# A change to a kernel

A Trainium2 kernel in raw Bass. Each change is traced through the code before it is run; then its result is given, and at the end why.

## The inputs

From the reference program:

~~~python
D_MODEL = 1024
BATCH = 1
SEQ = 1024
DEPTH = 2
DEC_BATCH = 8
DEC_SEQ = 4
PAST_LEN = 1024
PAGE_SIZE = 128
N_MIXERS = 2
N_SWA_LAYERS = (DEPTH + 1) // 2
N_MLA_LAYERS = DEPTH // 2
SWA_HEADS = 16
SWA_KV_HEADS = 4
SWA_GROUP = SWA_HEADS // SWA_KV_HEADS
SWA_HEAD_DIM = 64
WINDOW = 128
SWA_BLOCK = WINDOW
MLA_HEADS = 16
MLA_Q_LORA = 384
MLA_KV_LORA = 256
MLA_NOPE = 64
MLA_ROPE = 32
MLA_V = 64
MLA_Q_BLOCK = 128
ROPE_THETA = 10000.0
N_GROUPS = 8
EXPERTS_PER_GROUP = 8
N_EXPERTS = N_GROUPS * EXPERTS_PER_GROUP
TOP_K = 2
D_EXPERT = 256
MOE_BLOCK = 128
RMS_EPS = 1e-6
NEG_INF = -1e30
kernel_name = 'hybrid_swa_mla_hmoe_step'
~~~

The reference program's inputs, by name, type and shape:

~~~text
x_prompt: float32 [1, 1024, 1024]
x_sample: float32 [8, 4, 1024]
cache_swa_k: float32 [1, 8, 128, 4, 64]
cache_swa_v: float32 [1, 8, 128, 4, 64]
cache_mla_latent: float32 [1, 80, 128, 256]
cache_mla_krope: float32 [1, 80, 128, 32]
page_table: int32 [8, 8]
norm_attn: float32 [2, 1024]
norm_ffn: float32 [2, 1024]
norm_final: float32 [1024]
swa_w_qkv: float32 [1, 1024, 1536]
swa_b_qkv: float32 [1, 1536]
swa_sinks: float32 [1, 16]
swa_w_o: float32 [1, 1024, 1024]
swa_b_o: float32 [1, 1024]
mla_w_dqkv: float32 [1, 1024, 672]
mla_norm_q: float32 [1, 384]
mla_norm_kv: float32 [1, 256]
mla_w_uq: float32 [1, 384, 1536]
mla_w_uk: float32 [1, 256, 16, 64]
mla_w_uv: float32 [1, 256, 16, 64]
mla_w_o: float32 [1, 1024, 1024]
moe_w_group: float32 [2, 1024, 8]
moe_b_group: float32 [2, 8]
moe_w_expert: float32 [2, 1024, 64]
moe_b_expert: float32 [2, 64]
moe_w_gate: float32 [2, 64, 1024, 256]
moe_w_up: float32 [2, 64, 1024, 256]
moe_w_down: float32 [2, 64, 256, 1024]
~~~

## The kernel

This version passes the check below. Parts that the changes do not touch are left out, as marked.

~~~python
from contextlib import ExitStack
import numpy as np
import concourse.bass as bass
from concourse import mybir
F32 = mybir.dt.float32
I32 = mybir.dt.int32
ACT = mybir.ActivationFunctionType
ALU = mybir.AluOpType
AX = mybir.AxisListType
P = 128
D = 1024
SEQ = 1024
NB = 8
NT = 4
NS = NB * NT
PT = SEQ // P
TILES = PT + 1
ROWS = TILES * P
KC = D // P
HEADS = 16
KVH = 4
GRP = HEADS // KVH
HD = 64
WIN = 128
QKV = (HEADS + 2 * KVH) * HD
KVW = KVH * HD
QL = 384
KVL = 256
NOPE = 64
ROPE = 32
QD = NOPE + ROPE
DQ = QL + KVL + ROPE
PAGE = 128
PAGES = 8
NG = 8
EPG = 8
NE = NG * EPG
DE = 256
HALF = P // 2
EPAIRS = NE // 2
MAXOV = 32
OVPAIRS = MAXOV // 2
NCOL = EPAIRS + OVPAIRS
RING = 3
EPS = 1e-6
NEG = -1e30
SLOPES = [2.0 ** (-8.0 * h / HEADS) for h in range(1, HEADS + 1)]
PAD_ROW = 4096
def shape_constants():
    q = np.arange(P)[:, None]
    k = np.arange(2 * WIN)[None, :]
    dist = q + WIN - k
    ok = (dist >= 0) & (dist < WIN)
    swap = lambda a: np.roll(a, WIN, axis=1)
    later = np.where(ok, -dist, NEG)
    first = np.where(ok & (k >= WIN), -dist, NEG)
    sb = np.zeros((P, WIN + NT))
    for g in range(KVH):
        for j in range(GRP):
            for t in range(NT):
# ... lines 61 to 67 stand in the diff
    inv = np.power(np.float32(10000.0), -np.arange(ROPE // 2, dtype=np.float32) * np.float32(2.0) / np.float32(ROPE))
    ang = (pos[:, :, None] * inv.astype(np.float32)).astype(np.float32).astype(np.float64)
    rope = np.stack([np.cos(ang), np.sin(ang)], axis=2)
    valid = np.ones((P, TILES))
    valid[NS:, PT] = 0.0
    aid = (np.arange(TILES)[None, :] * P + q) * 2.0 + 1.0
    f = lambda a: np.ascontiguousarray(a, dtype=np.float32)
    return {
        "c_ident": f(np.eye(P)),
        "c_before": f(np.arange(P)[:, None] < np.arange(P)[None, :]),
        "c_iota": f(np.broadcast_to(np.arange(P), (P, P))),
# ... lines 79 to 85 stand in the diff
        "c_rank": f(np.broadcast_to(EPG - np.arange(EPG), (P, EPG))),
    }
def over_tiles(eng, body):
    body(0, 0, False)
    body(1, 1, False)
    with eng.Fori(2, PT - 1, 2) as t:
        body(t, 0, False)
        body(t + 1, 1, False)
    body(PT, 0, True)
def nth(t, s):
    return (t - s + 2) * 8
def wait_if(eng, sem, n):
    if not isinstance(n, int) or n > 0:
        eng.wait_ge(sem, n)
def wait_apart(eng, sem, n, passed):
    eng.wait_ge(sem, n)
    eng.sem_inc(passed, 1)
class Chain:
    def __init__(self, eng, sem, per_tile=0):
        self.eng, self.sem, self.per_tile, self.base, self.n = eng, sem, per_tile, 0, 0
    def tile(self, t):
        self.base, self.n = t * self.per_tile, 0
    def link(self, ins):
        self.n += 1
        ins.then_inc(self.sem, 1)
        self.eng.wait_ge(self.sem, self.base + self.n)
# ... lines 112 to 115 left out
class Phase:
# ... lines 117 to 123 left out
    def sb(self, name, shape, dt=F32):
        return self.stack.enter_context(self.nc.sbuf_tensor(self.tag + name, shape, dt))
    def ps(self, name, shape, dt=F32):
        return self.stack.enter_context(self.nc.psum_tensor(self.tag + name, shape, dt))
    def sem(self, name):
        self.taken.append(self.nc.alloc_semaphore(self.tag + name))
        return self.taken[-1]
    def sems(self, name, n):
        return [self.sem(f"{name}{i}") for i in range(n)]
def setup_phase(nc, io, dram, cst):
    with ExitStack() as stack:
        c = Phase(nc, stack, "s_")
        zeros = c.sb("zeros", [P, 2 * D])
        loaded, zeroed, stored = c.sem("loaded"), c.sem("zeroed"), c.sem("stored")
        block = stack.enter_context(nc.Block())
        @block.sync
        def _(eng):
            names = ["ident", "before", "iota", "causal", "rope", "valid", "aid", "rank"]
# ... lines 142 to 145 left out
        def _(eng):
            eng.wait_ge(zeroed, 1)
            pad = P - NS
            y = dram["expert_rows"].rearrange("(t k) d -> t (k d)", k=2)
            eng.dma_start(y[SEQ + NS:ROWS, :], zeros[0:pad, :]).then_inc(stored, 16)
            eng.dma_start(dram["x0"][NS:P, :], zeros[0:pad, 0:D]).then_inc(stored, 16)
            eng.dma_start(dram["x0"][0:NS, :], io["x_sample"].rearrange("b t d -> (b t) d")).then_inc(stored, 16)
# ... lines 153 to 157 left out
def swa_attention_phase(nc, io, dram, cst, space, outer):
    ident = cst["ident"]
    oT_all = space["oT"]
    PAIRS = HEADS // 2
    NU = PAIRS * PT
    with ExitStack() as stack:
        c = Phase(nc, stack, "a_")
        gain = c.sb("gain", [P, D])
        bias = c.sb("bias", [P, QKV])
# ... lines 167 to 173 left out
        ps_s = c.ps("ps_s", [P, 2, 2, 512])
        ps_p = c.ps("ps_p", [P, 4, P])
        ps_o = c.ps("ps_o", [P, 4, P])
        with ExitStack() as inner:
# ... lines 178 to 190 left out
            pT = c.sb("pT", [P, 2, 2, 2, 2, P])
            nm, den, tmp, esink = (c.sb(n, [P, HEADS]) for n in ("nm", "den", "tmp", "esink"))
            rdw = c.sb("rdw", [P, 2, 8, HD])
            rdB = c.sb("rdB", [P, 2, 4, P])
            w_in, small_in = c.sems("w_in", 3), c.sem("small_in")
            x_in = c.sems("x_in", 2)
            sq_done, ms_done, rms_done, h_done = (c.sem(n) for n in ("sq_done", "ms_done", "rms_done", "h_done"))
            t_made, t_done = c.sem("t_made"), c.sem("t_done")
            qkv_made, q_done, kv_done, klast_done = c.sem("qkv_made"), c.sem("q_done"), c.sem("kv_done"), c.sem("klast_done")
            s_made, s_done, p_done = c.sem("s_made"), c.sem("s_done"), c.sem("p_done")
            pT_made, pT_done, o_made, o_done = (c.sem(n) for n in ("pT_made", "pT_done", "o_made", "o_done"))
            es_in, es_done, rden_done = c.sem("es_in"), c.sem("es_done"), c.sem("rden_done")
            chain, kv_out = c.sem("chain"), c.sem("kv_out")
# ... lines 204 to 214 left out
            def _(eng):
# ... lines 216 to 218 left out
                for n in (2, 0, 1):
                    for k in range(0, KC, 2):
                        cols = slice(512 * n, 512 * n + 512)
                        eng.dma_start(w[:, k:k + 2, cols], wv[:, k:k + 2, cols]).then_inc(w_in[n], 16)
                    if n == 2:
                        eng.dma_start(x[:, 1, :], xp[1]).then_inc(x_in[1], 16)
                for t in range(2, TILES):
                    eng.wait_ge(h_done, t - 1)
                    eng.dma_start(x[:, t % 2, :], xp[t] if t < PT else dram["x0"][:]).then_inc(x_in[t % 2], 16)
# ... lines 228 to 233 left out
            def _(eng):
                eng.dma_start(gain[:], io["norm_attn"][0:1, :].partition_broadcast(P)).then_inc(small_in, 16)
                eng.dma_start(bias[:], io["swa_b_qkv"].partition_broadcast(P)).then_inc(small_in, 16)
                eng.dma_start(sink[:], io["swa_sinks"].partition_broadcast(P)).then_inc(small_in, 16)
                eng.dma_start(dist[:], io["c_swa_dist"]).then_inc(small_in, 16)
# ... lines 239 to 245 left out
                def turned(key, t):
                    eng.wait_ge(t_made, rounds[key, t] + 1)
                    src = ps_t[:].rearrange("p (c j) -> p c j", c=4)
# ... lines 249 to 258 left out
                def exps(m):
# ... lines 260 to 264 left out
                    for j in range(2):
                        hh = 2 * i + j
                        eng.activation(p[:, m % 2, j, :], s[:, m % 2, j, :], ACT.Exp,
                                       bias=nm[:, hh:hh + 1], accum_out=den[:, hh:hh + 1]).then_inc(p_done, 1)
# ... lines 269 to 416 left out
            def _(eng):
# ... lines 418 to 483 left out
                def turn(m):
                    eng.wait_ge(p_done, 2 * m + 2)
                    wait_if(eng, pT_done, m)
                    for j in range(2):
                        for b in range(2):
                            ins = eng.transpose(ps_p[:, 2 * j + b, :], p[:, m % 2, j, WIN * b:WIN * b + WIN], ident[:])
                    ins.then_inc(pT_made, 1)
# ... lines 491 to 549 left out
def swa_sample_attention(nc, io, dram, cst, oT_all, w_o, stack, q, klast, v, sink, ps_t, ps_q, ps_s, ps_p, ps_o):
    ident = cst["ident"]
    NK = WIN + NT
    with ExitStack() as inner:
# ... lines 554 to 557 left out
        bias = c.sb("bias", [P, NK])
# ... lines 559 to 562 left out
        nm, den, es, rden = (c.sb(n, [P, NB]) for n in ("nm", "den", "es", "rden"))
        pT = c.sb("pT", [P, NB, P])
        pnT = c.sb("pnT", [NT, NB, P])
# ... lines 566 to 568 left out
        s_made, s_added, chain, exped = c.sem("s_made"), c.sem("s_added"), c.sem("chain"), c.sem("exped")
        block = inner.enter_context(nc.Block())
        @block.sync
        def _(eng):
# ... lines 573 to 582 left out
            for n in range(2):
                for k in range(0, KC, 2):
                    cols = slice(512 * n, 512 * n + 512)
# ... lines 586 to 589 left out
        def _(eng):
            eng.wait_ge(cleared, 1)
            for g in range(KVH):
                for j in range(GRP):
                    r = 32 * g + NT * j
                    src = io["swa_sinks"][0:1, GRP * g + j:GRP * g + j + 1].partition_broadcast(NT)
# ... lines 596 to 603 left out
        def _(eng):
# ... lines 605 to 611 left out
            for g in range(KVH):
                src = ps_o[0:HD].rearrange("p a j -> p (a j)").rearrange("p (g j b t) -> p g j b t", g=KVH, j=GRP, b=NB)
# ... lines 614 to 616 left out
            src = ps_p[0:HD, 0, :].rearrange("p (g b t) -> p g b t", g=KVH, b=NB)
# ... lines 618 to 645 left out
            for cc in range(HEADS // 2):
                src = ps_o[:].rearrange("p a j -> p (a j)")[:, 0:KC * NS].rearrange("p (g b c t) -> p g c b t", g=KVH, b=NB, c=2)
                eng.tensor_copy(oT_all[:, cc, SEQ:SEQ + NS].rearrange("p (b t) -> p b t", b=NB), src[:, cc // 2, cc % 2]).then_inc(copied, 1)
        @block.tensor
        def _(eng):
# ... lines 651 to 666 left out
            for b in range(NB):
                bank = (ps_s[:, 0, 0, :], ps_s[:, 0, 1, :], ps_s[:, 1, 0, :])[b // 3]
# ... lines 669 to 683 left out
            flat = ps_o[:].rearrange("p a j -> p (a j)")
            for g in range(KVH):
                for b in range(NB):
                    at = (g * NB + b) * 2 * NT
# ... lines 688 to 694 left out
def tail_phase(nc, io, dram, cst, layer, space, lg, gates, loaded):
    ident = cst["ident"]
    T = TILES
    ORDER = [0, PT] + list(range(1, PT))
    oT_all, xr, w_o, misc = space["oT"], space["xr"], space["w_o"], space["misc"]
# ... lines 700 to 704 left out
    with ExitStack() as stack:
# ... lines 706 to 737 left out
        cols = c.sb("cols", [P, 2, EPAIRS])
# ... lines 739 to 754 left out
        w_in, small_in, wiped = c.sems("w_in", 2), c.sem("small_in"), c.sem("wiped")
# ... lines 756 to 762 left out
        (xT_made, xT_done, gu_made, act_done, h_done, hT_made, hT_done, y_made, y0_done, y1_done, ov_in, ov_made, over_done) = (
            c.sem(n) for n in ("xT_made", "xT_done", "gu_made", "act_done", "h_done", "hT_made", "hT_done",
                               "y_made", "y0_done", "y1_done", "ov_in", "ov_made", "over_done"))
# ... lines 766 to 769 left out
        NSMALL = 6 if layer == 0 else 5
# ... lines 771 to 1190 left out
        def _(eng):
# ... lines 1192 to 1259 left out
            def turn(k):
                eng.wait_ge(xg_in[k % 3], 16 * (k // 3) + 16)
                if k:
                    eng.wait_ge(xT_done, k)
                for i in range(KC):
                    ins = eng.transpose(ps_x[:, P * i:P * i + P], xg[:, k % 3, i::KC], ident[:])
                ins.then_inc(xT_made, 1)
# ... lines 1267 to 1337 left out
def mla_projection_phase(nc, io, dram, cst, gates, cT, krT, c_sample, w_uv):
    ident = cst["ident"]
    with ExitStack() as stack:
# ... lines 1341 to 1364 left out
        w_in, wq_in, wv_in, small_in = c.sem("w_in"), c.sem("wq_in"), c.sem("wv_in"), c.sem("small_in")
# ... lines 1366 to 1581 left out
def mla_prompt_phase(nc, io, dram, cst, cT, krT, oT_all, w_uv):
    GROUPS = ((7, 0, 6, 1), (5, 2, 4, 3))
    PLACE = {6: 0, 7: 1, 0: 2, 1: 3, 2: 0, 3: 1, 4: 2, 5: 3}
    UNITS = [(g, n, s) for g in range(2) for n in GROUPS[g] for s in range(2)]
    NU = len(UNITS)
    PAIRS = HEADS // 2
    RD_AT, KEYS_AT = (9, 1), 11
    ident = cst["ident"]
    SC = float(QD) ** -0.5
# ... lines 1591 to 1604 left out
    with ExitStack() as stack:
# ... lines 1606 to 1611 left out
        pT = [c.sb("pT0", [P, 2, 20, P]), c.sb("pT1", [P, 2, 24, P])]
        nm = c.sb("nm", [P, 2, NU])
        den = c.sb("den", [P, 2, 4, 2])
        rden = c.sb("rden", [P, 2, 4, 2])
        rdw = c.sb("rdw", [P, 2, 4, 2, HD])
        rdB = c.sb("rdB", [P, 2, 512])
        ps_s = c.ps("ps_s", [P, 2, SEQ])
        ps_p = c.ps("ps_p", [P, SEQ])
        ps_o = c.ps("ps_o", [P, 2, 512])
        wk_in, rot_in = c.sem("wk_in"), c.sem("rot_in")
        q_in = c.sems("q_in", 2)
        (v_made, v_done, kn_made, kn_done, s_made, nm_done, p_done, pT_made, pT_done, rden_done, rd_made, rd_done, chain) = (
            c.sem(n) for n in ("v_made", "v_done", "kn_made", "kn_done", "s_made", "nm_done", "p_done", "pT_made",
                               "pT_done", "rden_done", "rd_made", "rd_done", "chain"))
        o_made, o_done = c.sems("o_made", 2), c.sems("o_done", 2)
# ... lines 1627 to 1638 left out
        def _(eng):
# ... lines 1640 to 1645 left out
            def exps(m):
# ... lines 1647 to 1653 left out
                eng.activation(p[:, m % 2, 0:width], ps_s[:, m % 2, 0:width], ACT.Exp, bias=nm[:, 1, m % NU:m % NU + 1], scale=SC,
                               accum_out=den[:, g, PLACE[n], s:s + 1]).then_inc(p_done, 1)
# ... lines 1656 to 1662 left out
            def recips_out(r):
# ... lines 1664 to 1666 left out
                eng.copy(rdB[:, r % 2, :], ps_p[:, 0:512]).then_inc(rd_done, 1)
# ... lines 1668 to 1682 left out
        def _(eng):
            ch = Chain(eng, chain)
            def keys_out(cc):
                eng.wait_ge(kn_made, cc + 1)
                eng.tensor_copy(kT[0:NOPE, cc % 2, 1, :], ps_p[NOPE:P, :]).then_inc(kn_done, 1)
            def probs_out(m):
# ... lines 1689 to 1691 left out
                eng.wait_ge(pT_made, m + 1)
                wait_if(eng, o_made[g], m // NU)
                eng.tensor_copy(pT[g][:, s, blocks(n), :], ps_p[:, 0:P * n + P].rearrange("p (t j) -> p t j", j=P)).then_inc(pT_done, 1)
            def recips(r):
                eng.wait_ge(p_done, 8 * r + 8)
                wait_if(eng, rd_made, r - 1)
                ch.link(eng.reciprocal(rden[:, r % 2], den[:, r % 2]))
                eng.tensor_copy(rdw[:, r % 2], rden[:, r % 2].unsqueeze(3).to_broadcast([P, 4, 2, HD])).then_inc(rden_done, 1)
            def rows_out(r):
                cc, g = r // 2, r % 2
                eng.wait_ge(rd_done, r + 1)
                eng.wait_ge(o_made[g], cc + 1)
                if g:
                    eng.tensor_tensor(oT_all[:, cc, 2 * P:6 * P], ps_o[:, 1, :], rdB[:, 1, :], ALU.mult).then_inc(o_done[1], 1)
                else:
                    ch.link(eng.tensor_tensor(oT_all[:, cc, 6 * P:SEQ], ps_o[:, 0, 0:2 * P], rdB[:, 0, 0:2 * P], ALU.mult))
                    eng.tensor_tensor(oT_all[:, cc, 0:2 * P], ps_o[:, 0, 2 * P:], rdB[:, 0, 2 * P:], ALU.mult).then_inc(o_done[0], 1)
            keys_out(0)
            for m in range(NU * PAIRS):
# ... lines 1711 to 1713 left out
                eng.wait_ge(s_made, m + 1)
                ch.link(eng.tensor_tensor(ps_s[:, m % 2, P * n:width], ps_s[:, m % 2, P * n:width], cst["causal"][:], ALU.add))
                ch.link(eng.tensor_reduce(nm[:, 0, u:u + 1], ps_s[:, m % 2, 0:width], AX.X, ALU.max, negate=True))
                eng.tensor_scalar(nm[:, 1, u:u + 1], nm[:, 0, u:u + 1], SC, None, ALU.mult).then_inc(nm_done, 1)
# ... lines 1718 to 1731 left out
        def _(eng):
# ... lines 1733 to 1746 left out
            def scores(m):
# ... lines 1748 to 1752 left out
                if m >= 2:
                    eng.wait_ge(p_done, m - 1)
                for a in range(0, P * (n + 1), 512):
                    b = min(a + 512, P * (n + 1))
                    ins = eng.matmul(ps_s[:, m % 2, a:b], qT[:, cc % 2, s, P * n:P * n + P], kT[:, cc % 2, s, a:b], start=True, stop=True)
                ins.then_inc(s_made, 1)
            def turn(m):
                g, n, s = UNITS[m % NU]
                eng.wait_ge(p_done, m + 1)
                for t in range(n + 1):
                    ins = eng.transpose(ps_p[:, P * t:P * t + P], p[:, m % 2, P * t:P * t + P], ident[:])
                ins.then_inc(pT_made, 1)
            def recips_turn(r):
                eng.wait_ge(rden_done, r + 1)
                for i in range(4):
                    ins = eng.transpose(ps_p[:, P * i:P * i + P], rdw[:, r % 2, i].rearrange("p s d -> p (s d)"), ident[:])
                ins.then_inc(rd_made, 1)
            def values(r, i):
                cc, g = r // 2, r % 2
                if i == 0:
                    eng.wait_ge(pT_done, 8 * r + 8)
                    wait_if(eng, o_done[g], cc)
                steps = products(g)
                t = {0: (0, 1, 2, 4, 5, 6), 1: (0, 1, 2, 3, 4, 5)}[g][i]
                for n, (a, b, at, start, stop) in enumerate(steps[i]):
                    key = t
                    if g == 0:
                        key = a // 2 if a < 16 else (a - 16) // 2
                    for s in range(2):
                        h0 = HD * (2 * cc + s)
                        ins = eng.matmul(ps_o[HD * s:HD * s + HD, g, P * at:P * (at + b - a)], v[:, key, h0:h0 + HD],
                                         pT[g][:, s, a:b, :], start=start, stop=stop)
                if i == 5:
                    ins.then_inc(o_made[g], 1)
# ... lines 1787 to 1792 left out
            for m in range(NU * PAIRS):
# ... lines 1794 to 1799 left out
                    if r >= 0 and u % 8 < 6:
                        values(r, u % 8)
                    if m + 2 < NU * PAIRS:
                        scores(m + 2)
                    if after_keys:
                        eng.wait_ge(kn_done, 2 * cc + 4)
                    if after_rd:
                        eng.wait_ge(rd_done, 2 * cc + 1 if u == RD_AT[0] + 1 else 2 * cc)
                eng.wait_ge(pT_done, m)
                turn(m)
                if not special:
                    if m + 2 < NU * PAIRS:
                        scores(m + 2)
                    if r >= 0 and u % 8 < 6:
                        values(r, u % 8)
                if u == RD_AT[0] or (u == RD_AT[1] and cc):
                    eng.wait_ge(pT_done, m + 1)
                    recips_turn(r)
                if u == KEYS_AT and cc + 1 < PAIRS:
                    eng.wait_ge(pT_done, m + 1)
                    keys(cc + 1)
            eng.wait_ge(pT_done, NU * PAIRS)
            recips_turn(2 * PAIRS - 1)
# ... lines 1823 to 2014 stand in the diff
    with ExitStack() as stack:
        c = Phase(nc, stack, "f_")
        gain = c.sb("gain", [P, D])
        x = c.sb("x", [P, 2, D])
        yr = c.sb("yr", [P, 2, 2, D])
        out = c.sb("out", [P, 2, D])
        junk = c.sb("junk", [P, D])
        ss, ms, rms, rstd = (c.sb(n, [P, 2, 1]) for n in ("ss", "ms", "rms", "rstd"))
        small_in, chain = c.sem("small_in"), c.sem("chain")
        x_in, stored = c.sems("x_in", 2), c.sems("stored", 2)
        x3_done, sq_done, ms_done, rms_done, y_done = (c.sem(n) for n in ("x3_done", "sq_done", "ms_done", "rms_done", "y_done"))
        block = stack.enter_context(nc.Block())
        rows = dram["x_ffn"].rearrange("(t p) d -> t p d", p=P)
        ys = dram["expert_rows"].rearrange("(t p k) d -> t p k d", p=P, k=2)
        prompt = io["o_y_prompt"][0].rearrange("(t p) d -> t p d", p=P)
        @block.sync
        def _(eng):
            def body(t, sl, last):
                wait_if(eng, y_done, t - 1)
                eng.dma_start(x[:, sl, :], rows[t]).then_inc(x_in[sl], 16)
                eng.dma_start(yr[:, sl], ys[t]).then_inc(x_in[sl], 16)
            over_tiles(eng, body)
        @block.scalar
        def _(eng):
            eng.dma_start(gain[:], io["norm_final"].rearrange("(a d) -> a d", a=1).partition_broadcast(P)).then_inc(small_in, 16)
            def body(t, sl, last):
                eng.wait_ge(x3_done, t + 1)
                wait_if(eng, sq_done, t)
                eng.activation(junk[:], x[:, sl, :], ACT.Square, accum_out=ss[:, sl, :]).then_inc(sq_done, 1)
                eng.wait_ge(ms_done, t + 1)
                eng.activation(rms[:, sl, :], ms[:, sl, :], ACT.Sqrt).then_inc(rms_done, 1)
                eng.wait_ge(y_done, t + 1)
                if last:
                    eng.dma_start(io["o_y_sample"].rearrange("b t d -> (b t) d"), out[0:NS, sl, :]).then_inc(stored[sl], 16)
# ... lines 2049 to 2054 left out
        def _(eng):
            ch = Chain(eng, chain, 2)
            eng.wait_ge(small_in, 16)
            def body(t, sl, last):
# ... lines 2059 to 2070 left out
                eng.scalar_tensor_tensor(out=out[:, sl, :], in0=x[:, sl, :], scalar=rstd[:, sl, :], in1=gain[:],
                                         op0=ALU.mult, op1=ALU.mult).then_inc(y_done, 1)
            over_tiles(eng, body)
OUTPUTS = [
    ("o_y_prompt", (1, SEQ, D)), ("o_y_sample", (NB, NT, D)),
    ("o_swa_k_prompt", (1, 1, WIN, KVH, HD)), ("o_swa_v_prompt", (1, 1, WIN, KVH, HD)),
    ("o_swa_k_sample", (1, NB, WIN, KVH, HD)), ("o_swa_v_sample", (1, NB, WIN, KVH, HD)),
    ("o_mla_latent_prompt", (1, 1, SEQ, KVL)), ("o_mla_krope_prompt", (1, 1, SEQ, ROPE)),
    ("o_mla_latent_sample", (1, NB, NT, KVL)), ("o_mla_krope_sample", (1, NB, NT, ROPE)),
]
def reserve_rows(nc, outer, layer):
    right = lambda n, sh: outer.enter_context(nc.sbuf_tensor(n, sh, F32, side="right"))
    return {"oT": right(f"oT_all{layer}", [P, KC, ROWS])}
# ... lines 2084 to 2090 left out
def build(nc, io):
    dram = {
        "x0": nc.dram_tensor("x0", (P, D), F32).ap(),
        "x_attn": nc.dram_tensor("x_attn", (ROWS, D), F32).ap(),
        "x_ffn": nc.dram_tensor("x_ffn", (ROWS, D), F32).ap(),
        "normed": nc.dram_tensor("normed", (ROWS, D), F32).ap(),
        "expert_rows": nc.dram_tensor("expert_rows", (2 * ROWS, D), F32).ap(),
        "q_heads": nc.dram_tensor("q_heads", (HEADS, QD, ROWS), F32).ap(),
        "o_sample": nc.dram_tensor("o_sample", (NB, NT, HEADS, HD), F32).ap(),
    }
    with ExitStack() as stack:
        c = Phase(nc, stack, "")
        cst = {
            "ident": c.sb("ident", [P, P]), "before": c.sb("before", [P, P]), "iota": c.sb("iota", [P, P]),
# ... lines 2105 to 2111 left out
        for layer in range(2):
            with ExitStack() as outer:
# ... lines 2114 to 2116 left out
                else:
                    with ExitStack() as lat:
                        a = lambda n, sh: lat.enter_context(nc.sbuf_tensor(n, sh, F32))
                        cT, krT, c_sample = a("cT", [P, 2, ROWS]), a("krT", [QD, ROWS]), a("c_sample", [NS, KVL])
                        w_uv = a("w_uv", [P, 2, HEADS * HD])
# ... lines 2122 to 2140 left out
    io = {}
    for name, a in arrays.items():
        io[name] = nc.dram_tensor(name, a.shape, mybir.dt.from_np(a.dtype), kind="ExternalInput").ap()
    for name, shape in OUTPUTS:
        io[name] = nc.dram_tensor(name, shape, F32, kind="ExternalOutput").ap()
# ... lines 2146 to 2148 left out
~~~

## The check

Each version is built for the chip and then run in the instruction-level simulator with its race detector on. The run must end, and the outputs must be finite and agree with the reference within bounds. A version can fail by a data race, a semaphore race, a deadlock, NaN or inf, wrong values, a read of memory that it has not written, or a refusal by the build. The simulator fills memory that was never written with NaN and refuses most reads of bytes that still belong to an earlier tile. The race detector takes semaphore waits and drains, with what follows from them, as order. Queue order serves between TensorE's matmuls and transposes, except in the row-tile case below; on another engine it does not order a compute instruction's write after an earlier compute instruction's read, whatever the distance. It also counts as data races, when nothing orders them, two engines on one PSUM bank and 32-partition quadrant, reads included; two matmuls from different row tiles of one tiling mode into one bank and quadrant; and two Pool instructions in which different Q7 cores both read or both write the same 16 partitions, the cores being counted from each operand's start partition. A wait on an engine's compute instruction covers its earlier compute instructions. Most reads of SBUF or PSUM bytes last written under another tensor's name are refused, padding included.

## Change 1, to the kernel above

~~~diff
--- before.py
+++ after.py
@@ -61,7 +61,9 @@
                 dd = WIN + t - np.arange(WIN + NT)
                 sb[32 * g + 4 * j + t] = np.where((dd >= 0) & (dd < WIN), -SLOPES[GRP * g + j] * dd, NEG)
     causal = np.where(np.arange(P)[None, :] <= q, 0.0, NEG)
-    scausal = np.where(np.arange(NT)[None, :] <= (np.arange(HEADS * NT) % NT)[:, None], 0.0, NEG)
+    row, key = np.arange(P)[:, None, None], np.arange(NS)[None, None, :]
+    owner = 2 * np.arange(NB // 2)[None, :, None] + row // (HEADS * NT)
+    smask = np.where((key // NT == owner) & (key % NT <= row % NT), 0.0, NEG)
     pos = np.zeros((TILES, P), np.float32)
     pos[:PT] = np.arange(SEQ).reshape(PT, P)
     pos[PT, :NS] = SEQ + np.arange(NS) % NT
@@ -79,7 +81,7 @@
         "c_swa_dist": f(np.stack([swap(first), later, swap(later)], axis=1)),
         "c_swa_sample_bias": f(sb),
         "c_causal": f(causal),
-        "c_sample_causal": f(scausal),
+        "c_sample_mask": f(smask),
         "c_rope": f(rope.transpose(1, 0, 2, 3)),
         "c_valid": f(valid),
         "c_aid": f(aid),
@@ -1823,192 +1825,232 @@
             for i in range(6):
                 values(2 * PAIRS - 1, i)
 def mla_sample_phase(nc, io, dram, cst, cT, krT, c_sample, oT_all, w_uv):
+    TURNED = 10
+    BY_DVE = (4, 5)
+    BP = NB // 2
     ident = cst["ident"]
     SC = float(QD) ** -0.5
     R = HEADS * NT
+    def scalar_groups(m):
+        return m // TURNED * (TURNED - 2) + len([g for g in range(m % TURNED) if g not in BY_DVE])
+    def vector_groups(m):
+        return m - scalar_groups(m)
     with ExitStack() as stack:
         c = Phase(nc, stack, "g_")
         table = c.sb("table", [1, NB * PAGES], I32)
-        cp = c.sb("cp", [P, 3, PAGES, KVL])
-        rp = c.sb("rp", [P, 3, PAGES, ROPE])
+        cp = c.sb("cp", [P, 4, PAGES, KVL])
+        rp = c.sb("rp", [P, 2, PAGES, QD])
         w_uk = c.sb("w_uk", [P, 2, HEADS * NOPE])
-        w_ukT = c.sb("w_ukT", [NOPE, HEADS, 2, P])
-        qn = c.sb("qn", [NOPE, HEADS, NS])
-        qr = c.sb("qr", [ROPE, HEADS, NS])
-        qrb = c.sb("qrb", [ROPE, NB, HEADS, NT])
-        krn = c.sb("krn", [ROPE, NS])
+        w_ukT = c.sb("w_ukT", [P, HEADS // 2, 2, P])
+        qn = c.sb("qn", [P, HEADS // 2, NS])
+        qr = c.sb("qr", [QD, HEADS, NS])
+        qrb = c.sb("qrb", [QD, NB, HEADS, NT])
         qlat = c.sb("qlat", [P, 2, NB, HEADS, NT])
-        cn = c.sb("cn", [NT, NB, KVL])
         cpT = c.sb("cpT", [P, 2, 2, SEQ])
-        rpT = c.sb("rpT", [ROPE, SEQ])
-        causal = c.sb("causal", [R, NT])
-        p = c.sb("p", [R, SEQ + NT])
-        sn = c.sb("sn", [R, NT])
-        nm, den, rden = (c.sb(n, [R, 3]) for n in ("nm", "den", "rden"))
-        pT = c.sb("pT", [P, PAGES, R])
-        pnT = c.sb("pnT", [NT, R])
-        ol = c.sb("ol", [R, KVL])
+        rpT = c.sb("rpT", [QD, SEQ])
+        mask = c.sb("mask", [P, BP, NS])
+        p = c.sb("p", [P, SEQ + NS])
+        sn = c.sb("sn", [P, NS])
+        nm, den, rden = (c.sb(n, [P, 3]) for n in ("nm", "den", "rden"))
+        pT = c.sb("pT", [P, PAGES, P])
+        pnT = c.sb("pnT", [NS, P])
+        ol = c.sb("ol", [P, KVL])
         olT = c.sb("olT", [P, 2, HEADS, NB, NT])
-        ps_a = c.ps("ps_a", [P, D])
+        ps_a = c.ps("ps_a", [P, 2, 512])
         ps_s = c.ps("ps_s", [P, SEQ])
+        ps_p = c.ps("ps_p", [P, SEQ])
         ps_n = c.ps("ps_n", [P, 512])
-        ps_p = c.ps("ps_p", [P, 512])
         ps_o = c.ps("ps_o", [P, 512])
-        ps_u = c.ps("ps_u", [P, 512])
-        table_in, small_in, page_in = c.sem("table_in"), c.sem("small_in"), c.sems("page_in", 3)
-        (wT_made, wT_done, ql_made, ql_done, cT_made, cT_done, s_made, sn_done, p_done, pT_made, pT_done, o_made, o_done, oT_made,
-         oT_done, y_made, y_done, chain, den_done) = (c.sem(n) for n in (
-             "wT_made", "wT_done", "ql_made", "ql_done", "cT_made", "cT_done", "s_made", "sn_done", "p_done", "pT_made", "pT_done",
-             "o_made", "o_done", "oT_made", "oT_done", "y_made", "y_done", "chain", "den_done"))
+        table_in, small_in, page_in = c.sem("table_in"), c.sem("small_in"), c.sems("page_in", 4)
+        (wT_made, wT0_done, wT1_done, ql_made, ql_done, t_made, tA_done, tD_done, s_made, sn_done, p_done, pT_made, pA_done, pD_done,
+         o_made, o_done, oT_made, oT_done, y_made, y_done, chain, den_done) = (c.sem(n) for n in (
+             "wT_made", "wT0_done", "wT1_done", "ql_made", "ql_done", "t_made", "tA_done", "tD_done", "s_made", "sn_done", "p_done",
+             "pT_made", "pA_done", "pD_done", "o_made", "o_done", "oT_made", "oT_done", "y_made", "y_done", "chain", "den_done"))
+        NSMALL = 6
         block = stack.enter_context(nc.Block())
         @block.sync
         def _(eng):
             eng.dma_start(table[:], io["page_table"].rearrange("b (x n) -> x (b n)", x=1)).then_inc(table_in, 16)
             eng.wait_ge(table_in, 16)
             for b in range(NB):
-                if b >= 3:
-                    eng.wait_ge(o_made, b - 2)
+                if b >= 4:
+                    eng.wait_ge(o_made, (b - 4) // 2 + 1)
                 for n in range(PAGES):
                     i = b * PAGES + n
                     page = eng.value_load(table[0:1, i:i + 1], min_val=0, max_val=io["cache_mla_latent"].shape[1] - 1)
-                    eng.dma_start(cp[:, b % 3, n, :], io["cache_mla_latent"][0][page]).then_inc(page_in[b % 3], 16)
-                    eng.dma_start(rp[:, b % 3, n, :], io["cache_mla_krope"][0][page]).then_inc(page_in[b % 3], 16)
+                    eng.dma_start(cp[:, b % 4, n, :], io["cache_mla_latent"][0][page]).then_inc(page_in[b % 4], 16)
+                    eng.dma_start(rp[:, b // 2 % 2, n, NOPE * (b % 2):NOPE * (b % 2) + ROPE], io["cache_mla_krope"][0][page]).then_inc(page_in[b % 4], 16)
         @block.scalar
         def _(eng):
             eng.dma_start(w_uk[:], io["mla_w_uk"][0].rearrange("(c p) h d -> p c (h d)", p=P)).then_inc(small_in, 16)
-            eng.dma_start(qn[:], dram["q_heads"][:, 0:NOPE, SEQ:SEQ + NS].rearrange("h d r -> d h r")).then_inc(small_in, 16)
-            eng.dma_start(qr[:], dram["q_heads"][:, NOPE:QD, SEQ:SEQ + NS].rearrange("h d r -> d h r")).then_inc(small_in, 16)
-            eng.dma_start(causal[:], io["c_sample_causal"]).then_inc(small_in, 16)
-            eng.dma_start(krn[:], krT[NOPE:QD, SEQ:SEQ + NS]).then_inc(small_in, 16)
-            for b in range(NB):
-                eng.dma_start(cn[:, b, :], c_sample[NT * b:NT * b + NT, :]).then_inc(small_in, 16)
-            def latents_out(b):
-                for k in range(4):
-                    eng.wait_ge(cT_made, 5 * b + k + 1)
-                    eng.copy(cpT[:, b % 2, :, 256 * k:256 * k + 256],
-                             (ps_a[:, 0:512] if k % 2 == 0 else ps_a[:, 512:]).rearrange("p (c j) -> p c j", c=2)).then_inc(cT_done, 1)
-            latents_out(0)
-            for b in range(NB):
-                if b + 1 < NB:
-                    latents_out(b + 1)
-                eng.wait_ge(sn_done, b + 1)
-                if b:
-                    eng.wait_ge(pT_made, b)
-                    eng.wait_ge(den_done, b)
-                eng.activation(p[:, 0:SEQ], ps_s[0:R, :], ACT.Exp, bias=nm[:, 2:3], scale=SC, accum_out=den[:, 0:1]).then_inc(p_done, 1)
+            for s in range(2):
+                eng.dma_start(qn[NOPE * s:NOPE * s + NOPE], dram["q_heads"][s::2, 0:NOPE, SEQ:SEQ + NS].rearrange("h d r -> d h r")).then_inc(small_in, 16)
+                eng.dma_start(qr[NOPE * s:NOPE * s + ROPE], dram["q_heads"][:, NOPE:QD, SEQ:SEQ + NS].rearrange("h d r -> d h r")).then_inc(small_in, 16)
+            eng.dma_start(mask[:], io["c_sample_mask"]).then_inc(small_in, 16)
+            def latents_out(i, groups):
+                for g in groups:
+                    j, k = g // 6, (g - 6 if g >= 6 else g)
+                    eng.wait_ge(t_made, TURNED * i + g + 1)
+                    eng.copy(cpT[:, j, :, 256 * k:256 * k + 256], ps_a[:, g % 2, :].rearrange("p (c j) -> p c j", c=2)).then_inc(tA_done, 1)
+            eng.wait_ge(wT_made, 2)
+            eng.copy(w_ukT[:, 4:8].rearrange("p h c j -> p (h c j)"), ps_p[:]).then_inc(wT1_done, 1)
+            latents_out(0, (0, 1, 2, 3, 6, 7, 8, 9))
+            for i in range(BP):
+                if i + 1 < BP:
+                    latents_out(i + 1, (0, 1, 2, 3))
+                eng.wait_ge(sn_done, i + 1)
+                if i:
+                    eng.wait_ge(pT_made, 2 * i)
+                    eng.wait_ge(den_done, i)
+                eng.activation(p[:, 0:SEQ], ps_s[:], ACT.Exp, bias=nm[:, 2:3], scale=SC, accum_out=den[:, 0:1]).then_inc(p_done, 1)
                 eng.activation(p[:, SEQ:], sn[:], ACT.Exp, bias=nm[:, 2:3], scale=SC, accum_out=den[:, 1:2]).then_inc(p_done, 1)
+                eng.wait_ge(pT_made, 2 * i + 1)
+                wait_if(eng, o_made, i)
+                eng.copy(pT[:, 0:4, :].rearrange("p a r -> p (a r)"), ps_p[:, 0:512]).then_inc(pA_done, 1)
+                if i + 1 < BP:
+                    latents_out(i + 1, (6, 7, 8, 9))
         @block.vector
         def _(eng):
             ch = Chain(eng, chain)
             ch.link(eng.memset(oT_all[:, :, SEQ + NS:], 0.0))
-            eng.wait_ge(small_in, 16 * (5 + NB))
-            ch.link(eng.tensor_copy(qrb[:].rearrange("p b h t -> p h b t"), qr[:].rearrange("p h (b t) -> p h b t", b=NB)))
-            for r in range(4):
-                eng.wait_ge(wT_made, r + 1)
-                eng.tensor_copy(w_ukT[:, 4 * r:4 * r + 4].rearrange("p h c j -> p (h c j)"), ps_a[0:NOPE, :]).then_inc(wT_done, 1)
+            ch.link(eng.memset(rp[:, :, :, ROPE:NOPE], 0.0))
+            eng.wait_ge(wT_made, 1)
+            eng.tensor_copy(w_ukT[:, 0:4].rearrange("p h c j -> p (h c j)"), ps_a[:].rearrange("p a b -> p (a b)")).then_inc(wT0_done, 1)
+            for s in range(2):
+                r = slice(NOPE * s, NOPE * s + ROPE)
+                ch.link(eng.tensor_copy(qrb[r].rearrange("p b h t -> p h b t"), qr[r].rearrange("p h (b t) -> p h b t", b=NB)))
+            eng.wait_ge(ql_made, 1)
             for k in range(2):
-                eng.wait_ge(ql_made, 1)
-                for b in range(NB):
-                    src = ps_s[:, 512 * k:512 * k + 512].rearrange("p (h b t) -> p h b t", h=HEADS, b=NB)[:, :, b, :]
-                    ch.link(eng.tensor_copy(qlat[:, k, b], src))
+                for s in range(2):
+                    src = ps_s[:, 512 * s + 256 * k:512 * s + 256 * k + 256].rearrange("p (c b t) -> p c b t", c=HEADS // 2, b=NB)
+                    ch.link(eng.tensor_copy(qlat[:, k].rearrange("p b (c s) t -> p s c b t", s=2)[:, s], src))
             eng.sem_inc(ql_done, 1)
-            for b in range(NB):
-                eng.wait_ge(cT_made, 5 * b + 5)
-                for half, bank in enumerate((ps_n, ps_u)):
-                    eng.tensor_copy(rpT[:, 512 * half:512 * half + 512], bank[0:ROPE, :]).then_inc(cT_done, 1)
-                eng.wait_ge(s_made, b + 1)
-                ch.link(eng.tensor_tensor(sn[:], ps_n[0:R, 0:NT], causal[:], ALU.add))
-                ch.link(eng.tensor_reduce(nm[:, 0:1], ps_s[0:R, :], AX.X, ALU.max, negate=True))
+            def rope_out(i):
+                for half in range(2):
+                    eng.wait_ge(t_made, TURNED * i + 5 + half)
+                    eng.tensor_copy(rpT[:, 512 * half:512 * half + 512], ps_a[0:QD, half, :]).then_inc(tD_done, 1)
+            rope_out(0)
+            for i in range(BP):
+                eng.wait_ge(s_made, i + 1)
+                ch.link(eng.tensor_tensor(sn[:], ps_n[:, 0:NS], mask[:, i], ALU.add))
+                ch.link(eng.tensor_reduce(nm[:, 0:1], ps_s[:], AX.X, ALU.max, negate=True))
                 ch.link(eng.tensor_reduce(nm[:, 1:2], sn[:], AX.X, ALU.max, negate=True))
-                ch.link(eng.tensor_tensor(nm[:, 2:3], nm[:, 0:1], nm[:, 1:2], ALU.min))
-                ch.link(eng.tensor_scalar(nm[:, 2:3], nm[:, 2:3], SC, None, ALU.mult))
+                ch.link(eng.tensor_scalar(nm[:, 2:3], nm[:, 0:1], nm[:, 1:2], SC, ALU.min, ALU.mult))
                 eng.sem_inc(sn_done, 1)
-                eng.wait_ge(p_done, 2 * b + 2)
+                if i + 1 < BP:
+                    rope_out(i + 1)
+                eng.wait_ge(p_done, 2 * i + 2)
                 ch.link(eng.tensor_tensor(rden[:, 0:1], den[:, 0:1], den[:, 1:2], ALU.add))
                 ch.link(eng.reciprocal(rden[:, 1:2], rden[:, 0:1]))
                 eng.sem_inc(den_done, 1)
-                eng.wait_ge(pT_made, b + 1)
-                eng.tensor_copy(pT[:].rearrange("p a r -> p (a r)"), ps_p[:]).then_inc(pT_done, 1)
-                eng.tensor_copy(pnT[:], ps_n[0:NT, 0:R]).then_inc(pT_done, 1)
-                eng.wait_ge(o_made, b + 1)
-                eng.tensor_scalar(ol[:], ps_o[0:R, 0:KVL], rden[:, 1:2], None, ALU.mult).then_inc(o_done, 1)
-                eng.wait_ge(oT_made, b + 1)
+                eng.wait_ge(pT_made, 2 * i + 2)
+                eng.tensor_copy(pT[:, 4:8, :].rearrange("p a r -> p (a r)"), ps_p[:, 512:]).then_inc(pD_done, 1)
+                eng.tensor_copy(pnT[:], ps_n[0:NS, P:2 * P]).then_inc(pD_done, 1)
+                eng.wait_ge(o_made, i + 1)
+                eng.tensor_scalar(ol[:], ps_o[:, 0:KVL], rden[:, 1:2], None, ALU.mult).then_inc(o_done, 1)
+                eng.wait_ge(oT_made, i + 1)
                 for k in range(2):
-                    eng.tensor_copy(olT[:, k, :, b, :], ps_u[:, R * k:R * k + R].rearrange("p (h t) -> p h t", h=HEADS)).then_inc(oT_done, 1)
+                    eng.tensor_copy(olT[:, k, :, 2 * i:2 * i + 2, :].rearrange("p h j t -> p j h t"),
+                                    ps_n[:, 256 + P * k:256 + P * k + P].rearrange("p (j h t) -> p j h t", j=2, h=HEADS)).then_inc(oT_done, 1)
             eng.wait_ge(y_made, 1)
-            eng.tensor_copy(oT_all[:, :, SEQ:SEQ + NS], ps_a[:, 0:HEADS // 2 * NS].rearrange("p (c r) -> p c r", r=NS)).then_inc(y_done, 1)
+            eng.tensor_copy(oT_all[:, :, SEQ:SEQ + NS], ps_p[:, 0:HEADS // 2 * NS].rearrange("p (c r) -> p c r", r=NS)).then_inc(y_done, 1)
         @block.tensor
         def _(eng):
-            eng.wait_ge(small_in, 16 * (5 + NB))
-            for r in range(4):
-                if r:
-                    eng.wait_ge(wT_done, r)
+            eng.wait_ge(small_in, 16 * NSMALL)
+            for half, bank in enumerate((ps_a[:].rearrange("p a b -> p (a b)"), ps_p)):
                 for i in range(4):
                     for k in range(2):
-                        hh = 4 * r + i
-                        ins = eng.transpose(ps_a[0:NOPE, (2 * i + k) * P:(2 * i + k + 1) * P], w_uk[:, k, NOPE * hh:NOPE * hh + NOPE], ident[:])
+                        cc = 4 * half + i
+                        ins = eng.transpose(bank[:, (2 * i + k) * P:(2 * i + k + 1) * P], w_uk[:, k, P * cc:P * cc + P], ident[:])
                 ins.then_inc(wT_made, 1)
-            eng.wait_ge(wT_done, 4)
-            for hh in range(HEADS):
+            eng.wait_ge(wT0_done, 1)
+            for cc in range(HEADS // 2):
+                if cc == 4:
+                    eng.wait_ge(wT1_done, 1)
                 for k in range(2):
-                    ins = eng.matmul(ps_s[:, 512 * k + NS * hh:512 * k + NS * hh + NS], w_ukT[:, hh, k, :], qn[:, hh, :], start=True, stop=True)
+                    for s in range(2):
+                        r = slice(NOPE * s, NOPE * s + NOPE)
+                        at = 512 * s + 256 * k + NS * cc
+                        ins = eng.matmul(ps_s[:, at:at + NS], w_ukT[r, cc, k, :], qn[r, cc, :], start=True, stop=True)
             ins.then_inc(ql_made, 1)
+            def pages(i):
+                for b in (2 * i, 2 * i + 1):
+                    eng.wait_ge(page_in[b % 4], 16 * 2 * PAGES * (b // 4 + 1))
+            def turn(i, groups):
+                for g in groups:
+                    m = TURNED * i + g
+                    if m >= 2:
+                        if (m - 2) % TURNED in BY_DVE:
+                            eng.wait_ge(tD_done, vector_groups(m - 1))
+                        else:
+                            eng.wait_ge(tA_done, scalar_groups(m - 1))
+                    if g in BY_DVE:
+                        for n in range(4):
+                            ins = eng.transpose(ps_a[0:QD, g % 2, P * n:P * n + P], rp[:, i % 2, 4 * (g - 4) + n, :], ident[:])
+                    else:
+                        j, k = g // 6, (g - 6 if g >= 6 else g)
+                        for half in range(2):
+                            for n in range(2):
+                                ins = eng.transpose(ps_a[:, g % 2, 256 * half + P * n:256 * half + P * n + P],
+                                                    cp[:, (2 * i + j) % 4, 2 * k + n, P * half:P * half + P], ident[:])
+                    ins.then_inc(t_made, 1)
+            pages(0)
+            turn(0, range(TURNED))
             eng.wait_ge(ql_done, 1)
-            def latents_turn(b):
-                sl = b % 3
-                eng.wait_ge(page_in[sl], 16 * 2 * PAGES * (b // 3 + 1))
-                for k in range(4):
-                    if b or k >= 2:
-                        eng.wait_ge(cT_done, 6 * b + k - 1 if k >= 2 else 6 * b)
-                    bank = ps_a[:, 0:512] if k % 2 == 0 else ps_a[:, 512:]
-                    for half in range(2):
-                        for n in range(2):
-                            ins = eng.transpose(bank[:, 256 * half + P * n:256 * half + P * n + P], cp[:, sl, 2 * k + n, P * half:P * half + P], ident[:])
-                    ins.then_inc(cT_made, 1)
-            latents_turn(0)
-            for b in range(NB):
-                sl = b % 3
-                if b:
-                    eng.wait_ge(pT_done, 2 * b)
-                    eng.wait_ge(oT_done, 2 * b)
-                for n in range(PAGES):
-                    bank = ps_n if n < 4 else ps_u
-                    ins = eng.transpose(bank[0:ROPE, P * (n % 4):P * (n % 4) + P], rp[:, sl, n, :], ident[:])
-                ins.then_inc(cT_made, 1)
-                eng.wait_ge(cT_done, 6 * b + 6)
-                lhs = [qlat[:, k, b].rearrange("p h t -> p (h t)") for k in range(2)] + [qrb[:, b].rearrange("p h t -> p (h t)")]
+            for i in range(BP):
+                eng.wait_ge(tA_done, (TURNED - 2) * (i + 1))
+                eng.wait_ge(tD_done, 2 * (i + 1))
+                flat = lambda ap: ap.rearrange("p h t -> p (h t)")
                 for half in range(2):
                     cols = slice(512 * half, 512 * half + 512)
-                    for k, rhs in enumerate((cpT[:, b % 2, 0, cols], cpT[:, b % 2, 1, cols], rpT[:, cols])):
-                        eng.matmul(ps_s[0:R, cols], lhs[k], rhs, start=k == 0, stop=k == 2)
-                new = slice(SEQ + NT * b, SEQ + NT * b + NT)
-                for k, rhs in enumerate((cT[:, 0, new], cT[:, 1, new], krn[:, NT * b:NT * b + NT])):
-                    ins = eng.matmul(ps_n[0:R, 0:NT], lhs[k], rhs, start=k == 0, stop=k == 2)
+                    for k in range(3):
+                        for j in range(2):
+                            b, r = 2 * i + j, slice(NOPE * j, NOPE * j + ROPE)
+                            lhs, rhs = (flat(qlat[:, k, b]), cpT[:, j, k, cols]) if k < 2 else (flat(qrb[r, b]), rpT[r, cols])
+                            eng.matmul(ps_s[R * j:R * j + R, cols], lhs, rhs, start=k == 0, stop=k == 2)
+                for k in range(3):
+                    for j in range(2):
+                        b = 2 * i + j
+                        if k < 2:
+                            lhs, rhs = flat(qlat[:, k, b]), cT[:, k, SEQ:SEQ + NS]
+                        else:
+                            lhs, rhs = flat(qrb[NOPE:QD, b]), krT[NOPE:QD, SEQ:SEQ + NS]
+                        ins = eng.matmul(ps_n[R * j:R * j + R, 0:NS], lhs, rhs, start=k == 0, stop=k == 2)
                 ins.then_inc(s_made, 1)
-                if b + 1 < NB:
-                    latents_turn(b + 1)
-                eng.wait_ge(p_done, 2 * b + 2)
+                if i + 1 < BP:
+                    pages(i + 1)
+                    turn(i + 1, range(6))
+                eng.wait_ge(p_done, 2 * i + 2)
                 for n in range(PAGES):
-                    eng.transpose(ps_p[:, R * n:R * n + R], p[:, P * n:P * n + P], ident[0:R, 0:R])
-                ins = eng.transpose(ps_n[0:NT, 0:R], p[:, SEQ:], ident[0:R, 0:R])
+                    ins = eng.transpose(ps_p[:, P * n:P * n + P], p[:, P * n:P * n + P], ident[:])
+                    if n == 3:
+                        ins.then_inc(pT_made, 1)
+                ins = eng.transpose(ps_n[0:NS, P:2 * P], p[:, SEQ:], ident[:])
                 ins.then_inc(pT_made, 1)
-                eng.wait_ge(pT_done, 2 * b + 2)
-                if b:
-                    eng.wait_ge(o_done, b)
+                if i + 1 < BP:
+                    turn(i + 1, (6, 7))
+                eng.wait_ge(pA_done, i + 1)
+                eng.wait_ge(pD_done, 2 * i + 2)
+                wait_if(eng, o_done, i)
                 for n in range(PAGES):
-                    eng.matmul(ps_o[0:R, 0:KVL], pT[:, n, :], cp[:, sl, n, :], start=n == 0, stop=False)
-                ins = eng.matmul(ps_o[0:R, 0:KVL], pnT[:], cn[:, b, :], start=False, stop=True)
+                    for j in range(2):
+                        eng.matmul(ps_o[R * j:R * j + R, 0:KVL], pT[:, n, R * j:R * j + R], cp[:, (2 * i + j) % 4, n, :], start=n == 0, stop=False)
+                for j in range(2):
+                    ins = eng.matmul(ps_o[R * j:R * j + R, 0:KVL], pnT[:, R * j:R * j + R], c_sample[:], start=False, stop=True)
                 ins.then_inc(o_made, 1)
-                eng.wait_ge(o_done, b + 1)
+                if i + 1 < BP:
+                    turn(i + 1, (8, 9))
+                eng.wait_ge(o_done, i + 1)
+                wait_if(eng, oT_done, 2 * i)
                 for k in range(2):
-                    ins = eng.transpose(ps_u[:, R * k:R * k + R], ol[:, P * k:P * k + P], ident[0:R, 0:R])
+                    ins = eng.transpose(ps_n[:, 256 + P * k:256 + P * k + P], ol[:, P * k:P * k + P], ident[:])
                 ins.then_inc(oT_made, 1)
-            eng.wait_ge(oT_done, 2 * NB)
+            eng.wait_ge(oT_done, 2 * BP)
             for cc in range(HEADS // 2):
                 for k in range(2):
                     for s in range(2):
                         hh = 2 * cc + s
-                        ins = eng.matmul(ps_a[HD * s:HD * s + HD, NS * cc:NS * cc + NS], w_uv[:, k, HD * hh:HD * hh + HD],
+                        ins = eng.matmul(ps_p[HD * s:HD * s + HD, NS * cc:NS * cc + NS], w_uv[:, k, HD * hh:HD * hh + HD],
                                          olT[:, k, hh].rearrange("p b t -> p (b t)"), start=k == 0, stop=k == 1)
             ins.then_inc(y_made, 1)
 def final_phase(nc, io, dram, cst, gates):
~~~

### Trace

**Step 1. The hunks.**
- Hunk 1: `scausal` becomes `smask`, shape [128, 4, 32], built from `owner`, `key` and `row`.
- Hunk 2: input `c_sample_causal` is renamed `c_sample_mask`.
- Hunk 3, tiles: batches are handled in pairs (`BP` = 4). `cp` has 4 slots. `rp` is [P, 2, 8, 96]. `w_ukT`, `qn`, `qr`, `qrb`, `rpT`, `p`, `pT` and `ol` are reshaped. `cn` and `krn` go. PSUM holds `ps_a`, `ps_s`, `ps_p` (2 banks each), `ps_n` and `ps_o` (1 each). New semaphores include `t_made`, `tA_done`, `tD_done`, `pA_done`, `pD_done`, `wT0_done` and `wT1_done`.
- Hunk 3, sync: pages go into `cp[:, b % 4]` and `rp[:, b // 2 % 2, n, 0:32 or 64:96]`.
- Hunk 3, scalar: small loads, `latents_out`, and copies out of `ps_p`.
- Hunk 3, vector: a memset of the `rp` gap, `rope_out`, and the softmax statistics.
- Hunk 3, tensor: `turn`, paired matmuls, and the final product into `ps_p`.

**Step 2. Space and mask.** PSUM needs 2+2+2+1+1 = 8 banks, which is exactly the count available. `cp` grows from 24 to 32 KiB per partition and `rp` from 3 to 6 KiB, while `w_ukT` falls from 16 to 8 KiB. The net growth is small. For pair i and row r, `owner` is 2i + r // 64, which matches `ps_n[R * j:R * j + R]` holding batch 2i + j.

**Step 3. `small_in`.** Scalar issues `w_uk` (1), then for s = 0, 1 `qn` and `qr` (4), then `mask` (1). That is 6 DMAs and a total of 96. Tensor waits `16 * NSMALL` = 96, so the count agrees. Vector lost its own `small_in` wait. It now waits `wT_made >= 1` before reading `qr`, and that increment follows tensor's wait for 96. `qr` and `mask` are covered through that chain.

**Step 4. The gap columns of `rp`.** The DMAs write columns 0:32 (b even) and 64:96 (b odd). Columns 32:64 are written only by vector's second instruction, `ch.link(eng.memset(rp[:, :, :, ROPE:NOPE], 0.0))`. The transposes read `rp[:, i % 2, 4 * (g - 4) + n, :]`, all 96 columns. Is the memset ordered before that read? Vector's next instruction increments `wT0_done`, and tensor waits `wT0_done >= 1` before `turn(0, ...)`. That wait closes it. The DMA bytes and the memset bytes are disjoint.

**Step 5. `qr` and `qrb` partitions.** Partitions 0:32 and 64:96 are loaded and copied. The matmuls read `qrb[r, b]` with r = 0:32 or 64:96, and `qrb[NOPE:QD, b]`. Partitions 32:64 are never read. `ql_done` follows the linked copies and tensor waits on it before scoring.

**Step 6. `turn` and `ps_a`.** Bank g % 2 is reused by group m after group m − 2 has been copied out.
- m = 2: (m − 2) = 0 is scalar's, wait `tA_done >= scalar_groups(1)` = 1.
- m = 6: (m − 2) = 4 is vector's, `vector_groups(5)` = 5 − 4 = 1.
- m = 7: `vector_groups(6)` = 2.
- m = 8: `scalar_groups(7)` = 5, which is the copy of group 6.
- m = 10: `scalar_groups(9)` = 7, group 8.
- m = 39: `scalar_groups(38)` = 24 + 6 = 30, group 7 of pair 3.

Groups 0 and 1 of pair 0 follow `wT0_done`, which frees `ps_a`. The bank reuse is ordered throughout.

**Step 7. `cpT` across pairs.** The second index is now `j`, the batch within the pair, so there is no double buffer. Scalar's `latents_out(i + 1, ...)` waits `t_made >= 10(i+1) + g + 1`. Those transposes are issued after the score matmuls of pair i, and a wait on a TensorE instruction covers its earlier ones. The overwrite therefore follows the reads. `rope_out(i + 1)` is ordered the same way.

**Step 8. The `qlat` matmuls.** `s` = 0 uses rows 0:64 into `ps_s` columns below 512, and `s` = 1 uses rows 64:128 into columns from 512. The row tiles differ and the banks differ, so they do not collide.

**Step 9. The score matmuls.** For k < 2 the contraction covers 128 rows. For k = 2, j = 0 uses rows 0:32 into `ps_s[0:64, cols]` and j = 1 uses rows 64:96 into `ps_s[64:128, cols]`. The bank is shared but the quadrants are 0–1 against 2–3, and half 1 uses the other bank. In `ps_n`, both k = 2 matmuls use row tile 64. Each `start` clears only its own quadrants, as the Trainium skill, "PSUM — Partial Sum Buffer", describes the zero region. No conflict arises here.

**Step 10. Reuse of `rp` slots.** Sync waits `o_made >= (b - 4) // 2 + 1` for b ≥ 4. Batches 4 and 5 wait for 1, and 6 and 7 wait for 2. Pair 0's reads of `cp` slots 0, 1 and `rp` slot 0 precede `o_made` = 1. `pages(2)` waits `page_in[0]`, `page_in[1]` ≥ 512. Tensor reaches `pages(2)` in trip 1, after `o_made` = 1 was issued, so no cycle forms.

**Step 11. `ps_p`.** Scalar reads bank 0 after `pT_made >= 2i + 1` (n = 3) while tensor writes bank 1. Vector reads bank 1 after 2i + 2. The transposes of trip i + 1 follow `pA_done` and `pD_done` of trip i. The first ones follow `wT1_done`. Vector's write of `pT[:, 4:8]` follows `pT_made` 2i + 2, which covers the previous value matmuls.

**Step 12. `ps_n`, one bank with three uses.** Scores sit in columns 0:32, `pnT` in 128:256, and the `ol` transposes in 256:512. At the end of trip 0, tensor writes `ps_n[:, 256 + P * k:...]` and increments `oT_made` to 1. Vector waits for `oT_made >= 1` and issues two `tensor_copy` reads of `ps_n[:, 256:512]` on all 128 partitions, incrementing `oT_done`.

Tensor enters trip 1 and waits `tA_done >= 16` and `tD_done >= 4`. Do these cover vector's `olT` copies? `tD_done` = 4 comes from `rope_out(1)`, issued in vector's trip 0 before `den_done`, well ahead of the `olT` copies. `tA_done` = 16 is scalar's copy of group 9, which depends on `t_made` = 20 and not on `oT_done`. Tensor then runs `eng.matmul(ps_n[R * j:R * j + R, 0:NS], ...)`.

The old loop head held `eng.wait_ge(oT_done, 2 * b)`. The new code has `wait_if(eng, oT_done, 2 * i)` only just before the `ol` transposes, at the end of the trip. Nothing orders trip 1's score writes against vector's reads of the same bank and quadrants. The columns are disjoint, but the Trainium skill, "PSUM — Partial Sum Buffer", states that a different address in the same bank and quadrant still collides. The gap recurs at trips 2 and 3.

**Step 13. Remaining places.** The `pnT` transpose follows `p_done`, which follows `sn_done`, so vector's `ps_n` reads are done by then. The `ps_s` writes of trip i + 1 follow the `p_done` wait of trip i. `nm` is rewritten after vector's `p_done` wait. Scalar in trip i does `latents_out(i + 1, 0..3)`, then the exponentials, which matches tensor's `turn(i + 1, range(6))`. Groups 6–9 follow `pA_done`, and `turn(i + 1, (6, 7))` needs only `tD_done`, so no deadlock appears. Who writes `c_sample` and `krT` lies in lines left out.

**Step 14. Forecast.** The build is expected to succeed, and pair 0 runs in order. At the start of trip 1, TensorE's score matmuls into `ps_n` columns 0:32 are unordered against VectorE's `olT` copies from `ps_n` columns 256:512. The pair is unordered on every schedule, so the detector is expected to report a PSUM bank conflict.

Verdict before the run: it fails with a data race (chance of passing: 6 in 100).

### Result

The version failed with a data race.

~~~text
PsumBankConflict: PSUM bank conflict (core 0): PE WRITE(g_ps_n) and the earlier DVE READ(g_ps_n) both use PSUM bank 6, partitions 0-31, and nothing orders them: the earlier instruction is DVE instruction #1707 and engine PE is only synchronized with DVE instructions through #1705.
Prior Instruction I-14118 : DVE TensorCopy out=[dt.float32@g_olT_set+512:[[1024, 128], [4, 2], [32, 16], [1, 4]]] in=[dt.float32@g_ps_n_set+384:[[512, 128], [1, 128]]]  update:S[g_oT_done]++1
Current Instruction I-14424 :  PE Matmult out=[dt.float32@g_ps_n_set:[[512, 64], [1, 32]]] in=[dt.float32@cT_set+1024:[[2304, 128], [1, 32]], dt.float32@g_qlat_set+128:[[1024, 128], [1, 64]]] start_tensor_calc=True stop_tensor_calc=False tile_size=(128, 64) tile_position=(0, 0) 
~~~

## Trying a fix

Step 12 found this fault: the DVE read of `g_ps_n` (I-14118, incrementing `g_oT_done`) meets the PE score matmul (I-14424) in bank 6, partitions 0-31, and PE knows DVE only through #1705. The repair moves the `oT_done` wait ahead of the `ps_n` scores.

~~~diff
--- before.py
+++ after.py
@@ -2009,4 +2009,5 @@
                             lhs, rhs = (flat(qlat[:, k, b]), cpT[:, j, k, cols]) if k < 2 else (flat(qrb[r, b]), rpT[r, cols])
                             eng.matmul(ps_s[R * j:R * j + R, cols], lhs, rhs, start=k == 0, stop=k == 2)
+                wait_if(eng, oT_done, 2 * i)
                 for k in range(3):
                     for j in range(2):
@@ -2042,5 +2043,4 @@
                     turn(i + 1, (8, 9))
                 eng.wait_ge(o_done, i + 1)
-                wait_if(eng, oT_done, 2 * i)
                 for k in range(2):
                     ins = eng.transpose(ps_n[:, 256 + P * k:256 + P * k + P], ol[:, P * k:P * k + P], ident[:])
~~~

At trip i the count 2 * i is exactly the two `olT` copies of each earlier pair, so every later write to `ps_n` follows them. Those copies need only `oT_made` = i, issued at the end of trip i - 1, so no cycle forms. The later `ol` transposes stay covered by the earlier wait. The remaining risk is a fault hidden behind this one, in the pairing, in values or in left-out lines. Chance of passing: 88 in 100.

The patched version passed the check.

The run confirms the moved wait: the conflict on `g_ps_n` is gone and no other fault shows in the simulator; the patched version was not run on a chip. The patch cures the fault. It gives up the overlap of the previous pair's `olT` copies with the `ps_n` scores, which the bank forbids, and with the TensorE instructions queued behind those scores; the `ps_s` scores may still overlap the copies. No hunk was run alone, and no printed line needs the same mend.

## Why change 1 failed

The Trainium skill, "PSUM — Partial Sum Buffer", gives the rule: two engines on one bank and quadrant collide even at disjoint columns. Before the change the `ol` transposes had `ps_u` to themselves at that point, and the wait at the loop head also held back the scores. By that page a chip is harmed when the accesses overlap: error 1004 and wrong reads (not run). The twelve `ps_s` matmuls in between are no ordering.

The trace in hindsight. Step 12 decided it: it listed the three uses of `ps_n` and found the moved `oT_done` wait, and the run named that pair.

Step 2 is wrong on one side point: its "net growth" leaves out `cn`, and with that tile's 8 KiB per partition gone the phase's SBUF tiles shrink by about 3 KiB in all.

The patched version differs from the failing one only in the place of that wait, and its pass shows, for the simulator, no fault at the places of steps 6 to 11, among them the row tiles of step 9. Step 13 left the writers of `c_sample` and `krT` to left-out lines; the pass shows no fault there in the simulator.

To carry over. When a change packs several uses into one PSUM bank, check for any two accesses by different engines to one 32-partition quadrant of that bank, reads included and also from one trip to the next, that waits or drains, with what follows from them, order the two, even at disjoint columns. A wait moved to guard only the same columns does not do this.
